# A change to a kernel

A Trainium2 kernel in Tile. Each change is traced through the code before it is run; then its result is given, and at the end why.

## The inputs

From the reference program:

~~~python
D_MODEL = 1024
BATCH = 1
SEQ = 1024
DEPTH = 2
DEC_BATCH = 8
DEC_SEQ = 8
PAST_LEN = 512
PAGE_SIZE = 128
N_META = 16
N_A_LAYERS = DEPTH // 2
N_B_LAYERS = DEPTH - N_A_LAYERS
H_A = 8
DK_A = D_MODEL // (2 * H_A)
DV_A = D_MODEL // H_A
CHUNK_A = 64
GATE_CAP = 15.0
H_B = 16
DH_B = D_MODEL // H_B
Q_BLOCK = 128
D_FF = -(-8 * D_MODEL // (3 * 256)) * 256
EPS = 1e-6
kernel_name = 'fox_mlstm_yoco_step'
_drawn_inputs = setup_inputs
def setup_inputs(seed: int = 0) -> dict:
    key = jax.random.key(seed)
    ks = jax.random.split(key, 32)
    f32 = jnp.float32
    n_pages = PAST_LEN // PAGE_SIZE
    n_phys = (DEC_BATCH * n_pages * 5) // 4
    HK, HV, HD = H_A * DK_A, H_A * DV_A, H_B * DH_B
    def nrm(k, shape, scale=1.0):
        return jax.random.normal(k, shape, f32) * scale
    def gain(k, shape):
        return 1.0 + 0.05 * jax.random.normal(k, shape, f32)
    page_table = jax.random.permutation(ks[8], n_phys)[:DEC_BATCH * n_pages].reshape(DEC_BATCH, n_pages).astype(jnp.int32)
    return {
        'x_prompt': nrm(ks[0], (BATCH, SEQ, D_MODEL)),
        'x_sample': nrm(ks[1], (DEC_BATCH, DEC_SEQ, D_MODEL)),
        'state_C': nrm(ks[2], (N_A_LAYERS, DEC_BATCH, H_A, DK_A, DV_A), 0.5),
        'state_n': nrm(ks[3], (N_A_LAYERS, DEC_BATCH, H_A, DK_A), 0.5),
        'state_m': nrm(ks[4], (N_A_LAYERS, DEC_BATCH, H_A)),
        'cache_k': nrm(ks[5], (n_phys, PAGE_SIZE, H_B, DH_B)),
        'cache_v': nrm(ks[6], (n_phys, PAGE_SIZE, H_B, DH_B)),
        'cache_logf': jax.nn.log_sigmoid(3.0 + nrm(ks[7], (n_phys, PAGE_SIZE, H_B))),
        'page_table': page_table,
        'meta_tokens': nrm(ks[9], (N_META, D_MODEL)),
        'norm_a': gain(ks[10], (N_A_LAYERS, D_MODEL)),
        'w_in_a': nrm(ks[11], (N_A_LAYERS, D_MODEL, 2 * HK + 2 * HV + 2 * H_A), D_MODEL ** -0.5),
        'b_ig_a': nrm(ks[12], (N_A_LAYERS, H_A), 0.5),
        'b_fg_a': 3.0 + nrm(ks[13], (N_A_LAYERS, H_A), 0.5),
        'mh_norm_a': gain(ks[14], (N_A_LAYERS, H_A, DV_A)),
        'w_out_a': nrm(ks[15], (N_A_LAYERS, HV, D_MODEL), HV ** -0.5),
        'norm_kv': gain(ks[16], (D_MODEL,)),
        'w_kvf': nrm(ks[17], (D_MODEL, 2 * HD + H_B), D_MODEL ** -0.5),
        'b_fg_b': 3.0 + nrm(ks[18], (H_B,), 0.5),
        'k_norm_b': gain(ks[19], (DH_B,)),
        'norm_b': gain(ks[20], (N_B_LAYERS, D_MODEL)),
        'w_qo_b': nrm(ks[21], (N_B_LAYERS, D_MODEL, HD + D_MODEL), D_MODEL ** -0.5),
        'q_norm_b': gain(ks[22], (N_B_LAYERS, DH_B)),
        'w_out_b': nrm(ks[23], (N_B_LAYERS, HD, D_MODEL), HD ** -0.5),
        'norm_ffn': gain(ks[24], (DEPTH, D_MODEL)),
        'w_gate_up': nrm(ks[25], (DEPTH, D_MODEL, 2 * D_FF), D_MODEL ** -0.5),
        'w_down': nrm(ks[26], (DEPTH, D_FF, D_MODEL), D_FF ** -0.5),
        'norm_final': gain(ks[27], (D_MODEL,)),
    }
def setup_inputs(seed=0):
    import zlib
    import numpy as np
    out = dict(_drawn_inputs(seed))
    spreads = {}
    factors = {'cache_logf': 2.945, 'norm_b': 8.0, 'q_norm_b': 8.0}
    for name, (base, spread) in spreads.items():
        noise = np.random.default_rng([zlib.crc32(name.encode()), seed]).standard_normal(out[name].shape)
        drawn = base * np.exp(spread * noise) if base else spread * noise
        out[name] = __import__('jax').numpy.asarray(drawn.astype(out[name].dtype))
    for name, factor in factors.items():
        out[name] = (out[name] * factor).astype(out[name].dtype)
    return out
~~~

## The kernel

This version passes the check below. Parts that the changes do not touch are left out, as marked.

~~~python
from contextlib import ExitStack
import concourse.bass as bass
import concourse.tile as tile
from concourse import mybir
from concourse.masks import make_identity
F32 = mybir.dt.float32
F32R = mybir.dt.float32r
I32 = mybir.dt.int32
AF = mybir.ActivationFunctionType
ALU = mybir.AluOpType
AX = mybir.AxisListType
PSUM = bass.MemoryType.PSUM
DRAM = bass.MemoryType.DRAM
P = 128
D = 1024
KT = D // P
# ... lines 17 to 23 left out
TT = [(0, T0)] + [(T0 + P * i, T0 + P * (i + 1)) for i in range(SEQ // P)]
NT = len(TT)
GRP = [(0, 1, 2), (3, 4, 5), (6, 7, 8)]
TS = [(TT[g[0]][0], TT[g[-1]][1]) for g in GRP]
SL = max(b - a for a, b in TS)
HA, DK, DV = 8, 64, 128
HB, DH = 16, 64
DFF = 2816
NF = DFF // P
PAGE, NPG = 128, 4
PAST = PAGE * NPG
# ... lines 35 to 37 left out
G_A, G_F, G_KV, G_B, G_FIN, G_MH = 0, 8, 24, 32, 40, 48
NG = 56
LOW = (7, 8, 9, 6)
BLOCKS = ((17, 15, 18, 10), (8, 2, 9, 13), (12, 1, 5, 4), (14, 0, 11, 7), (6, 3))
SAME = {16: 4, 19: 14}
STAGED = (15, 18, 10, 2, 9, 13, 12, 1, 5, 4, 6, 14, 0, 11)
SINGLE = {17: (1, 1), 8: (0, 0), 7: (1, 3), 3: (0, 2)}
SUMS = ((10, (0, 1), (0, 2), -1), (13, 10, (1, 1), -1), (15, 13, (1, 2), 1), (18, (0, 0), (1, 1), 1),
        (2, (0, 0), (1, 0), -1), (9, 2, (1, 3), 1), (12, (1, 0), (1, 3), -1), (1, 10, 12, 1),
        ((5, 4), 1), (11, 9, (0, 3), -1), (0, (0, 1), (1, 1), -1), ((6, 14), 0))
# ... lines 48 to 71 stand in the diff
        (15, 1, ((1, 1, -1),), None, True), (0, -1, ((1, 2, -1),), (1, 2), False),
        (6, 1, ((1, 2, 1),), None, True), (7, -1, ((0, 2, -1),), (0, 2), False))
class PairWeights:
    def __init__(self, net, w, slots, H):
        self.net, self.w, self.H, self.slots = net, w, H, slots
        self.both = [(slots[2 + g], slots[LOW[g]]) for g in range(4)]
        self.at = {r: (g, i) for g, b in enumerate(BLOCKS) for i, r in enumerate(b)}
    def raw(self, x, f, k, n=1):
        at, o = (self.slots[f], 0) if x < 2 else (self.H[x % 2], f * KT * P)
        o += k * 2 * P
        return at[:, o : o + n * 2 * P]
    def load(self, x):
        c0 = x % 2 * DFF + x // 2 * 2 * P
        for f in range(2):
            self.net.nc.sync.dma_start(self.raw(x, f, 0, 4).rearrange("p (k n) -> p k n", k=KT),
# ... lines 87 to 91 left out
    def place(self, r, n=1, low=True):
        g, i = self.at[r]
        return self.both[g][low][:, i * 2 * P : (i + n) * 2 * P]
# ... lines 95 to 104 left out
    def sums(self, x, part=slice(None)):
# ... lines 106 to 114 left out
    def split(self, x, g):
        runs = []
        for r in BLOCKS[g]:
            at = self.staged(r) if r in STAGED else None
            if at and runs and runs[-1][2] and runs[-1][2][0] is at[0] and runs[-1][2][1] + runs[-1][1] == at[1]:
                runs[-1][1] += 1
            else:
                runs.append([r, 1, at])
        for r, n, _ in runs:
            src = self.source(x, r, n)
            self.net.split(src, self.place(r, n, False), self.place(r, n))
    def part(self, r):
        return [self.place(SAME.get(r, r), 1, low).rearrange("p (k n) -> p k n", k=2) for low in (False, True)]
class Mix:
    def __init__(self, net, H, g, pp):
        self.net, self.nc, self.H, self.g, self.pp = net, net.nc, H, g, pp
# ... lines 131 to 133 left out
    def add(self, o, a, b, pool=False):
        (self.nc.gpsimd if pool else self.nc.vector).tensor_tensor(out=o, in0=a, in1=b, op=ALU.add)
    def sub(self, o, a, b, pool=False):
        (self.nc.gpsimd if pool else self.nc.vector).tensor_tensor(out=o, in0=a, in1=b, op=ALU.subtract)
# ... lines 138 to 171 left out
    def places(self, at, rs):
# ... lines 173 to 228 left out
class Net:
    def __init__(self, ctx, tc, I, O):
        self.ctx, self.tc, self.nc, self.I, self.O = ctx, tc, tc.nc, I, O
        self.n = 0
    def pool(self, name, bufs=1, **kw):
        if kw.get("space") is not DRAM:
            kw.setdefault("reuse_waits", "tile")
        return self.tc.tile_pool(name=name, bufs=bufs, **kw)
    def uid(self, s):
        self.n += 1
        return f"{s}_{self.n}"
# ... lines 240 to 245 left out
        nc, I = self.nc, self.I
        c = self.ctx.enter_context(self.pool("const"))
        self.dram = self.ctx.enter_context(self.tc.tile_pool(name="scr", bufs=1, space=DRAM))
# ... lines 249 to 270 left out
        self.wp = ctx.enter_context(self.pool(self.uid("wpool"), **(side or {"side": "right"})))
# ... lines 272 to 309 left out
    def split(self, src, hi, lo):
        self.nc.scalar.copy(hi, src)
        self.nc.vector.tensor_tensor(out=lo, in0=src, in1=hi.bitcast(F32), op=ALU.subtract)
# ... lines 313 to 346 left out
    def tm_proj(self, pieces, g, pp, tag, bufs, evac, then=None, halves=None, only=None):
        n = sum(p.shape[1] for p in pieces)
        halves = halves or [self.tm_half(pieces, g, z) for z in range(2)]
        for i, (t0, t1) in enumerate(TT):
            if only is not None and i != only:
                continue
            m = t1 - t0
            ps = pp.tile([P, 512], F32, name=self.uid("tmps"), tag=tag, bufs=bufs)
            for k in range(KT):
                wh, wl = halves[k // 4]
                xh, xl = self.x_tile(i, k)
                self.mm3(ps[:m, :n], xh, xl, wh[:, k % 4, :], wl[:, k % 4, :], k == 0, k == KT - 1)
            evac(i, m, ps)
            if then and i % 3 == 2:
                then(i // 3)
    def add_sq(self, H, t, m, sp, x, late=KT - 1):
        nc = self.nc
        t0, t1 = TS[t]
# ... lines 365 to 373 left out
    def norm_x(self, H, t, g, sp, pp, inplace=False, psum=False):
        nc = self.nc
        t0, t1 = TS[t]
# ... lines 377 to 405 left out
    def run(self):
        nc, tc, I, O, ctx = self.nc, self.tc, self.I, self.O, self.ctx
# ... lines 408 to 410 left out
        self.wmin = 0
        self.slots = None
        self.spare = []
        self.comb = {}
        cy, cb = ExitStack(), ExitStack()
        with ExitStack() as c1:
            self.xp = c1.enter_context(self.pool("x"))
            with ExitStack() as c2:
# ... lines 419 to 423 left out
                H = [v[:, : KT * SL].rearrange("p (k n) -> p k n", k=KT) for v in vt]
# ... lines 425 to 434 left out
                slots[x] = wp.tile([P, n], F32R, name=self.uid("slot"))
# ... lines 436 to 438 left out
            H = [hp.tile([P, KT, SL], F32, name=f"Ht{t}") for t in range(3)]
            self.mlp(H, I["w_out_b"][0], 1, early=(cw, slots, ws))
    def mlp(self, H, w, l, heads=None, cb=None, early=None):
        nc = self.nc
        E = mybir.EngineType
        fixed, order = ExitStack(), ExitStack()
        self.sums = {}
        full = H
        H = [h[:, :, : t1 - t0] for h, (t0, t1) in zip(full, TS)]
        flat = [h.rearrange("p k n -> p (k n)") for h in full]
        with self.pool(self.uid("nsp")) as sp, self.pool(self.uid("npp"), bufs=2, space=PSUM) as pn:
# ... lines 450 to 465 left out
            if cb:
                cw = cb
                wp = cw.enter_context(self.pool(self.uid("slots"), side="right"))
                slots = {x: wp.tile([P, self.wmin], F32 if x < 2 else F32R, name=self.uid("slot")) for x in range(10)}
            else:
                cw, slots, ws = early
                wp = cw.enter_context(self.pool(self.uid("slots"), side="right"))
                for x in (4, 9, 5, 6):
                    slots[x] = wp.tile([P, KT * P], F32R, name=self.uid("slot"))
            with ExitStack() as c:
# ... lines 476 to 478 left out
                wp = c.enter_context(self.pool(self.uid("wo")))
# ... lines 480 to 487 left out
                for m in range(len(ws), KT):
                    cut = lambda a: a[:, : KT * P].rearrange("p (k n) -> p k n", k=KT)
                    if cb:
                        raw = cut(slots[m % 3 - 1]) if m % 3 else wp.tile([P, KT, P], F32, name=self.uid("woraw"), tag="raw", bufs=1)
                    else:
                        raw = cut(slots[1 - m % 2])
# ... lines 494 to 518 left out
                weights = PairWeights(self, self.I["w_gate_up"][l], slots, flat)
                mix = Mix(self, full, G_F + 8 * l, pn)
                pad = lambda: nc.gpsimd.memset(full[0][:, :, TS[0][1] :], 0.0)
                if heads:
# ... lines 523 to 533 left out
                    for t, m in ((0, 3), (1, 0), (1, 1), (0, 4), (1, 2), (0, 5), (1, 3), (0, 6), (1, 4), (0, 7), (1, 5),
# ... lines 535 to 541 left out
                        elif t and m > 4:
                            for _ in range(3):
                                next(run, None)
                    for _ in run:
                        pass
                else:
# ... lines 548 to 550 left out
                    run = mix.zero()
                    weights.load(0)
                    for m in range(KT):
                        unit(1, m, m)
                        next(run, None)
                        if m > 4:
                            next(run, None)
                    for _ in run:
# ... lines 559 to 565 stand in the diff
                    if x != 6:
# ... lines 567 to 572 stand in the diff
                        weights.load(1)
                    if x in (5, 7):
                        weights.plain_split(1, (x - 5) // 2)
                for _ in run:
                    pass
                self.slots = slots
            with cw if not cb else ExitStack():
                def each(t, m, x):
                    if cb or t < 2 or x < KT - 2:
# ... lines 582 to 585 left out
                        if x == KT - 1:
                            nc.vector.tensor_tensor(out=self.sums[t], in0=self.sums[t], in1=self.sq(0)[:, :n], op=ALU.add)
                if cb:
# ... lines 589 to 597 stand in the diff
        setattr(cls, f.__name__, f)
        return f
    return deco
@_add(Net)
def load_x(self, sq, split):
    nc, I = self.nc, self.I
    with self.pool("lx", bufs=2) as lp, self.pool("lxp", bufs=2, space=PSUM) as pp:
# ... lines 605 to 616 left out
            r = lp.tile([P, 2], F32, name="r0", bufs=3)
# ... lines 618 to 635 left out
        for i, (t0, t1) in enumerate(TT):
# ... lines 637 to 656 left out
            ahead = i + (2 if i > 1 else 1)
# ... lines 658 to 688 left out
def phase_a(self, vt):
    nc, I, O = self.nc, self.I, self.O
    E = mybir.EngineType
# ... lines 692 to 696 left out
    with ExitStack() as c3:
# ... lines 698 to 710 left out
        with ExitStack() as cw, self.pool("ppA0", bufs=4, space=PSUM) as pp:
            self.wpools(cw, 3, 4)
            def part(c):
                c0 = 2 * HA * DK + 256 * c
                def evac(i, m, ps):
                    nc.scalar.copy(v(i)[:m, 2 * c : 2 * c + 2, :DV], ps[:m, :256].rearrange("p (h d) -> p h d", h=2))
                    if c == 3:
                        nc.scalar.copy(gates[:m, i, :], ps[:m, 256:272])
                return [w_in[:, c0 : c0 + 256]] + ([w_in[:, 3072:3088]] if c == 3 else []), evac
            with self.tc.manual_schedule(engines={E.PE, E.DVE, E.Activation}):
                cols, evac = part(3)
                held, ahead = [], []
                for i in self.load_x(v(NT - 1)[:, :, :DV], lambda z: held.append(self.tm_half(cols, None, z))):
                    if i > 5 and len(ahead) < 2:
                        ahead.append(self.tm_half(part(0)[0], None, i - 6))
                    if i > 1:
# ... lines 727 to 739 stand in the diff
        self.cache_prep()
        def qk_evict(m, t, ps):
# ... lines 742 to 746 left out
        def qk_out():
            for m in range(8):
                wh, wl = self.load_w([w_in[:, m * P : (m + 1) * P]])
                for t in (0, 1):
                    n = TS[t][1] - TS[t][0]
                    ps = pp.tile([P, 512], F32, name=self.uid("mmA"), tag="mmA")
                    self.fm_cols(ps[:, :n], wh, wl, t)
                    qk_evict(m, t, ps)
                    yield
# ... lines 756 to 768 left out
        def rest_out():
# ... lines 770 to 776 left out
            for x, (_, m, ts, evict) in enumerate(plan):
                wh, wl = ws.pop(0)
# ... lines 779 to 792 left out
        def heads(pp, tag, op, deep):
            ready, behind = [], []
            todo = [(t, h) for t in (0, 1, 2) for h in left[t]]
            def ahead():
# ... lines 797 to 807 left out
            def gate(t):
# ... lines 809 to 814 left out
                part = self.gate_head(t, left[t].pop(0), v, ready.pop(0)[0], pp, tag)
# ... lines 816 to 829 left out
def cache_prep(self):
    nc, I = self.nc, self.I
# ... lines 832 to 834 left out
    with self.pool("cp") as sp, self.pool("cpp", space=PSUM) as pp:
# ... lines 836 to 842 left out
        cs = sp.tile([P, PAST], F32, name="cs")
        lt = sp.tile([P, PAST], F32, name="csl")
        on = sp.tile([P, PAST], F32, name="cso")
# ... lines 846 to 855 left out
def rec_prep(self, kp, gates, rp, pp):
    nc, I, O = self.nc, self.I, self.O
    tm, den, ssq = self.fin
    if True:
# ... lines 860 to 901 left out
        if True:
# ... lines 903 to 956 left out
            for i0, i1 in ((0, 1), (1, 5), (5, NT)):
                ps = pp.tile([P, 4, 104], F32, name=self.uid("tps"), tag="r")
                L = TT[i0][1] - TT[i0][0]
# ... lines 960 to 971 left out
    nc, I, O = self.nc, self.I, self.O
# ... lines 973 to 976 left out
        for _ in range(n):
# ... lines 978 to 983 left out
    E = mybir.EngineType
# ... lines 985 to 987 left out
        r0 = cr.enter_context(self.pool("rec0"))
# ... lines 989 to 1068 left out
def chunk_load(self, i, rp, pp, kp, C, v, qkD, eD, wD, tm, eb=None):
    nc = self.nc
    t0, t1 = TT[i]
    L = t1 - t0
# ... lines 1073 to 1079 left out
    loads = [(qk[:, :, :L], qkD[:, :, t0:t1].rearrange("m p t -> p m t"))]
# ... lines 1081 to 1088 left out
    nc, I = self.nc, self.I
# ... lines 1090 to 1107 left out
def chunk_decay(self, i, R, tm, mask):
    nc = self.nc
    L = TT[i][1] - TT[i][0]
# ... lines 1111 to 1116 left out
def chunk_scores(self, i, R, rp, pp, kp, C, v, qkD, eD, wD, tm, f):
    nc = self.nc
    L = TT[i][1] - TT[i][0]
# ... lines 1120 to 1166 left out
def chunk_out(self, i, R, rp, pp, kp, C, v, qkD, eD, wD, tm, den, ssq, f, sp=None, exp=None):
    nc = self.nc
    L = TT[i][1] - TT[i][0]
    Cp = C[(i + 1) % 2]
    at, qw = R["eb"], R["qw"]
# ... lines 1172 to 1225 left out
def squares(self, i, rp, v, ssq, junk=None):
    L = TT[i][1] - TT[i][0]
# ... lines 1228 to 1232 left out
def first_states(self, R, sp, pp, v, wcS, bm, f):
# ... lines 1234 to 1247 left out
    L = T0
    for y, hx in R["nps"]:
        nc.gpsimd.tensor_copy(v(0)[:L, hx, :DV], y[:L])
    for _ in R["squares"]():
# ... lines 1252 to 1266 left out
def norm_heads(self, t, v, rp):
# ... lines 1268 to 1283 left out
    def part(x, i):
        L = TT[i][1] - TT[i][0]
        nc.vector.tensor_tensor(
            out=v(i)[:L, :, :DV], in0=v(i)[:L, :, :DV], in1=f[:L, x, :].unsqueeze(2).broadcast_to([L, HA, DV]),
            op=ALU.mult)
    parts = [lambda x=x, i=i: part(x, i) for x, i in enumerate(GRP[t])]
    if t == 2:
        self.late = parts
        yield
    for p in parts:
        p()
        yield
@_add(Net)
def gate_head(self, t, h, v, og, pp, tag):
# ... lines 1298 to 1303 left out
        t0, t1 = TT[i]
        nc.tensor.transpose(ps[:, t0 - g0 : t1 - g0], v(i)[: t1 - t0, h, :DV], self.ident[: t1 - t0, : t1 - t0])
    y = og[:, :n]
    nc.vector.scalar_tensor_tensor(out=y, in0=ps[:, :n], scalar=self.gain[:, G_MH + h : G_MH + h + 1], in1=y,
# ... lines 1308 to 1314 stand in the diff
    wd = I["w_down"][l]
    size = [b - a for a, b in TS]
    width = {"s1": 0, "s5": 0, "n10": 0, "n20": 0, "n21": 1}
    hT = {x: self.dram.tile([P, 7, size[x[1] if isinstance(x, tuple) else width.get(x, 2)]], F32, name=self.uid(f"hT{l}"))
          for x in (*{y for z in FIRST.values() for y in z}, *MINUS.values())}
    hT.update({t: self.dram.tile([P, 1, n], F32, name=f"hT{l}_{t}") for t, n in enumerate(size)})
    cg = ExitStack()
    with self.pool(f"fs{l}") as fp, self.pool(f"ffnp{l}", space=PSUM) as pp:
        fs0 = fp.tile([P, SL], F32, name=f"fs{l}")
        fp = cg.enter_context(self.pool(f"ffn{l}"))
        Tx = {x: tuple(fp.tile([P, 4, SL], F32R, name=f"T{l}_{x}{s}") for s in "hl") for x in (2, 1, 4)}
        more = [tuple(fp.tile([P, 2, SL], F32R, name=f"U{l}_{r}{s}") for s in "hl") for r in (9, 6)]
        weights.both.append(tuple(fp.tile([P, 4 * P], F32R, name=f"wl{l}{s}") for s in "hl"))
        col = lambda h, o: flat[h][:, o : o + SL]
        fs = {"s1": (self.ns[:, 0], col(2, 4 * SL)), "c15": (col(0, 6 * SL), col(2, 5 * SL)),
              "s2": (self.ns[:, 1], col(2, 6 * SL)), "e": (fs0, col(2, 7 * SL)), "t4": (col(1, 6 * SL), self.nr),
              "v2": (col(1, 7 * SL), col(0, 7 * SL))}
        turn = {"s2": "v2", "v2": "e", "e": "t4", "t4": "s2"}
        bank = lambda nm, tag: pp.tile([P, 512], F32, name=self.uid(nm), tag=tag, bufs=2 if tag == "f" else 4)
        tt = nc.vector.tensor_tensor
        add = lambda o, i, j: tt(out=o, in0=i, in1=j, op=ALU.add)
        sub = lambda o, i, j: tt(out=o, in0=i, in1=j, op=ALU.subtract)
        keep = {}
        negs = []
# ... lines 1339 to 1345 stand in the diff
                return h_put(o, t, 0)
# ... lines 1347 to 1356 stand in the diff
            n = min(hT[x].shape[2], hT[y].shape[2])
            nc.gpsimd.dma_start(hT[x][:, a:b, :n], hT[y][:, a:b, :n], accum_op=ALU.add)
        class Unit:
            def __init__(u, x):
                u.odd, u.f, u.b, u.c = x % 2, x // 2 * 2, {}, {}
                u.at = {}
                for c in fs:
# ... lines 1364 to 1366 left out
                    u.at[c] = fs[o][x % 2]
            def p(u, r, b):
                n = size[0] if r in PURE else SL
                new = b not in u.b
                if new:
                    u.b[b] = bank(f"m{b}", "f" if b in (1, 3) else "d")
                w, x = weights.part(r), mix.X[r]
# ... lines 1374 to 1377 left out
            def copy(u, c, b, n=SL):
                if c not in u.c:
                    u.c[c] = u.at[c]
                nc.scalar.copy(u.c[c][:, :n], u.b[b][:, :n])
            def mark(u, c, f, i, j, n=SL):
                g = lambda z: (u.b[z] if isinstance(z, int) else u.c[z])[:, :n]
                if c not in u.c:
                    u.c[c] = u.at[c]
                f(u.c[c][:, :n], g(i), g(j))
            def out(u, c, i, t):
# ... lines 1388 to 1394 stand in the diff
            def steps(u, v):
                z = size[0]
                u.p(17, 0)
                u.copy("s1", 0)
# ... lines 1399 to 1401 left out
                u.copy("c15", 2, z)
# ... lines 1403 to 1407 left out
                yield
# ... lines 1409 to 1457 left out
        wide = lambda a: a.rearrange("p k n -> p (k n)")
        steps = []
# ... lines 1460 to 1470 left out
        place = {x: [] for x in ("raw", "wh", "wl", "tmp", "xh", "xl")}
        wraw, wother, wpart, xraw, xpart = {}, {}, {}, {}, {}
        def w_load(e=nc.sync):
# ... lines 1474 to 1481 left out
            def get(t, z, k, j, n, o=0, d=wd):
                z, r = (slice(512 * z, 512 * z + 512), (7 * k + j) * P) if d is wd else (slice(0, 512), j * P)
                e.dma_start(t[:, o : o + n], d[r : r + n * P, z].rearrange("(k p) n -> p k n", p=P))
            js = [j for j in ts if j < 7]
            if js:
                if p in RAW:
                    get(w, *RAW[p], js[0], len(js))
                elif src:
                    wother[i] = place["raw"].pop(0)
                    get(w, *src[0], js[0], len(js))
                    get(wother[i], *src[1], js[0], len(js))
                else:
                    get(w, 0, 0, js[0], len(js), 0, self.comb[l][p])
            if len(js) < len(ts):
                get(w, last[0], 3, 0, 1, len(js))
            return True
        def w_sub(i):
# ... lines 1499 to 1505 stand in the diff
                n = len(steps[i][2])
                wpart[i] = [place[x].pop(0) for x in ("wh", "wl")]
                self.split(wraw[i][:, :n], *(t[:, :n] for t in wpart[i]))
                place["raw"].append(wraw[i])
        def x_load(e=nc.sync):
            i = len(xraw)
            if i == len(steps) or not place["tmp"]:
                return False
            p, _, ts, last, n, *_ = steps[i]
            xraw[i] = place["tmp"].pop(0)
# ... lines 1516 to 1537 left out
        def h_load(t, a, b):
            nc.gpsimd.dma_start(H[t][:, a:b], self.hD[:, a:b, TS[t][0] : TS[t][1]])
# ... lines 1540 to 1544 left out
        spare = ((self.ns[:, 1], fs0), (self.ns[:, 0], self.nr), (self.ns[:, 1], fs0))
        def direct(x, t):
            n, ends = size[t], []
            for f in range(2):
# ... lines 1549 to 1563 left out
                ends.append(evict)
# ... lines 1565 to 1571 left out
        m.sub(y(0, 1), y(0, 1), y(1, 1))
        m.sub(y(1, 1), y(1, 1), y(3, 0))
        m.cast(18, y(0, 1), -1.0)
        m.cast(6, y(1, 1))
        m.root(2)
        for evict in ends:
# ... lines 1578 to 1583 stand in the diff
            if i:
                m.rest_block(2, ks[i - 1])
            if i == 2:
                ends[0]()
        m.rest_block(2, last)
        ends[1]()
# ... lines 1590 to 1595 stand in the diff
        m.sub(y(1, 0), y(1, 0), y(1, 2))
        m.cast(10, y(1, 0))
# ... lines 1598 to 1600 left out
        m.sub(y(0, 0), y(0, 0), y(0, 2))
        m.cast(9, y(0, 0), -1.0)
        m.sub(y(2, 0), y(2, 0), y(1, 2))
        m.cast(13, y(2, 0), -1.0)
        m.rest(10, y(1, 0))
        m.sub(y(2, 2), y(0, 0), y(3, 2))
        m.add(y(3, 2), y(2, 0), y(3, 2))
        m.rest(9, y(0, 0), -1.0)
        m.rest(13, y(2, 0), -1.0)
# ... lines 1610 to 1615 stand in the diff
        m.cast(12, y(2, 1), -1.0)
        m.sub(y(0, 1), y(0, 1), y(1, 2))
        weights.sums(2)
        m.rest(8, y(1, 1))
        m.rest(12, y(2, 1), -1.0)
# ... lines 1621 to 1626 stand in the diff
        ends = direct(1, 2)
        m.cast(17, y(0, 1))
# ... lines 1629 to 1632 left out
        weights.load(3)
        weights.split(2, 1)
        ends[0]()
        m.rest(19, y(3, 1))
        weights.split(2, 4)
        weights.split(2, 2)
        ends[1]()
        weights.sums(3, slice(0, 9))
        u = Unit(2)
        for g, _ in enumerate(u.steps(None)):
            if g == 0:
                weights.split(2, 3)
            if g == 1:
                m.cast(7, y(2, 2), -1.0)
                m.rest(7, y(2, 2), -1.0)
                weights.split(3, 0)
                weights.sums(3, slice(9, None))
                weights.load(4)
            if g == 2:
                weights.split(3, 1)
                m.cast(3, y(3, 2), -1.0)
                m.rest(3, y(3, 2), -1.0)
# ... lines 1655 to 1660 stand in the diff
            for x in range(3, NF - 1):
                u = Unit(x)
                for g, _ in enumerate(u.steps(v)):
                    if g < 3:
                        if g < 2:
                            weights.split(x, 3 + g)
                        weights.split(x + 1, g)
                    if g == 1:
                        weights.sums(x + 1, slice(9, None))
                        if x + 2 < NF:
                            weights.load(x + 2)
                    if g == 2:
                        for y in ACCUMULATE.get(x, ()):
                            h_add(*y)
# ... lines 1675 to 1682 stand in the diff
            u = Unit(NF - 1)
            for g, _ in enumerate(u.steps(v)):
                if g < 2:
                    weights.split(NF - 1, 3 + g)
# ... lines 1687 to 1706 stand in the diff
                return r[-1].rearrange("p k n -> p (k n)")[:, : 2 * SL].rearrange("p (k n) -> p k n", k=2)
            self.ny = ny
# ... lines 1709 to 1717 left out
            for _ in tail:
                pass
# ... lines 1720 to 1727 stand in the diff
                x_load()
            w_sub(2)
# ... lines 1730 to 1737 stand in the diff
                    fin = fin()
                norms = after(t) if after else end(fin, pp, t)
            def evict(ev):
                for m in range(4):
                    for z, t, f in ev:
                        h = H[t][:, 4 * z + m]
                        tt(out=h, in0=h, in1=acc[m][:, : size[t]], op=ALU.add if f > 0 else ALU.subtract)
                for z, t, f in ev:
                    gone[z, t] = gone.get((z, t), 0) + 1
                    if gone[z, t] == sum(e[:2] == (z, t) for d in DOWN for e in d[2]):
                        x0 = 4 * ((1 - z, t) in gone and gone[1 - z, t] < 0)
                        gone[z, t] = -1
                        pend.extend(lambda t=t, m=4 * z + m, x=x0 + m: each(t, m, x) for m in range(4))
                        if x0 and t < 2:
                            pend.append(lambda t=t: ends(t))
            for i, (p, s, ts, last, n, lead, ev) in enumerate(steps):
# ... lines 1754 to 1760 stand in the diff
                            nc.tensor.matmul(acc[m][:, :c], w[a][:, k, m * P : m * P + P], x[b][:, k, :c],
                                             start=lead and k == q == 0, stop=k == len(ts) - 1 and q == 2,
                                             skip_group_check=True)
                for y, r in zip(("wh", "wl", "xh", "xl"), (*w, *x)):
                    place[y].append(r)
                if ev and (len(ts) == 1 or i == len(steps) - 1):
# ... lines 1767 to 1770 left out
                while len(wraw) <= i + 8 and w_load():
                    pass
                while len(xraw) <= i + 8 and x_load():
                    pass
                if ev and len(ts) == 2 and i < len(steps) - 1:
# ... lines 1776 to 1787 stand in the diff
                    if pend:
                        pend.pop(0)()
            if after:
                end(dp, pp, after(2))
            else:
# ... lines 1793 to 1819 stand in the diff
    return g
@_add(Net)
def final(self, H, t, gr, sp, pools):
    nc, O = self.nc, self.O
    pp, pn = pools
# ... lines 1825 to 1830 left out
    tiles = [(x, i, TT[i][0], TT[i][1]) for x, i in enumerate(GRP[t])]
# ... lines 1832 to 1834 left out
    for x, i, t0, t1 in tiles:
        L = t1 - t0
        for g in range(2):
# ... lines 1838 to 1852 left out
            for xx, gg in (((0, 0), (0, 1)) if x == 0 else ((x, g),)):
                _, ii, a, b = tiles[xx]
                L = b - a
# ... lines 1856 to 1865 left out
def first_values(self, fp, pp, norm):
    nc = self.nc
    self.value_scratch()
    halves = self.vhalves
    for t in range(3):
        vs = self.ny(f"vf{t}").rearrange("p k t -> p (k t)").rearrange("p (i d) -> p i d", i=3)
        for x, i in enumerate(GRP[t]):
            m = TT[i][1] - TT[i][0]
            ps = pp.tile([P, 512], F32, name=self.uid("tmps"), tag="f", bufs=2)
            for k in range(KT):
                wh, wl = halves[k // 4]
# ... lines 1877 to 1883 left out
def first_weights(self, z):
# ... lines 1885 to 1893 left out
def value_rows(self, t, i0, cs):
    O = self.O
    n = t.shape[1]
    flat = lambda a: a.rearrange("t h d -> t (h d)")
# ... lines 1898 to 1905 left out
def phase_b(self, ys, w7, cb):
    nc, I, O = self.nc, self.I, self.O
# ... lines 1908 to 1916 left out
    with self.pool("fb", bufs=2) as fp, self.pool("fbp", bufs=2, space=PSUM) as pp:
# ... lines 1918 to 1930 left out
        flat = lambda a: a.rearrange("t h d -> t (h d)")
        for c in (3, 1, 2):
            vs = fp.tile([P, NT, 256], F32, name=f"vst{c}", tag="vst")
            def evac(i, m, ps):
# ... lines 1935 to 1938 left out
            cs = slice(256 * c, 256 * c + 256)
# ... lines 1940 to 1949 left out
        for w, g, gi, dst in ((wkv, G_KV, 0, self.kD), (wqo, G_B, 1, self.qD)):
            gcol = gc[:, gi : gi + 1]
            for c in range(4):
                raw = fp.tile([P, NT, 256], F32, name=self.uid("raw"), tag="raw")
# ... lines 1954 to 1956 left out
                def evac(i, m, ps):
# ... lines 1958 to 1962 left out
                def turn(q, v4, c=c, raw=raw, gi=gi, gcol=gcol, dst=dst):
                    for hp in range(2):
# ... lines 1965 to 1980 left out
                        if q == 0:
                            st = ys[:, f] if gi else fp.tile([P, T0], F32, name=self.uid("bst"), tag="bst")
                            nc.vector.tensor_scalar(out=st, in0=ps[:, :T0], scalar1=gcol, scalar2=None, op0=ALU.mult)
                            if gi == 0:
                                nc.gpsimd.dma_start(self.kS[f], st)
                    if gi == 0:
                        nc.gpsimd.tensor_tensor(out=v4, in0=v4, in1=gn.unsqueeze(1).broadcast_to([P, 12, DH]),
                                                op=ALU.mult)
                    if gi == 0 and q == 2:
                        out_rows(raw, flat(O["p_k"][0]), flat(O["s_k"].rearrange("b t h d -> (b t) h d")),
                                 slice(256 * c, 256 * c + 256))
                def then(q, raw=raw, ss=ss, turn=turn):
# ... lines 1993 to 1995 left out
                    v4 = raw[:, qs, :].rearrange("p i (h d) -> p (i h) d", d=DH)
                    nc.vector.tensor_tensor(out=v4, in0=v4, in1=ss[:, qs, :].rearrange(
                        "p i h -> p (i h)").unsqueeze(2).broadcast_to([P, 12, DH]), op=ALU.mult)
# ... lines 1999 to 2009 stand in the diff
        n = TS[0][1]
        ps = pp.tile([P, 512], F32, name="og0ps", tag="b", bufs=4)
        self.fm_cols(ps[:, :n], *w0, 0)
        behind.pop()()
        for x in range(2):
            s = fp.tile([P, NT, 256], F32, name=f"og0s{x}", tag="vst").rearrange("p i d -> p (i d)")[:, 1900 : 1900 + n]
# ... lines 2016 to 2019 left out
    with self.pool("spp") as sp, self.pool("sp2", bufs=2) as s2, self.pool("gb", bufs=3) as fp, \
            self.pool("spps", bufs=2, space=PSUM) as pp:
        def gates():
            for m in range(7):
                if m == 4:
                    self.w7 = gate(7, keep=w7)
                wh, wl = gate(m) if m else w0
# ... lines 2027 to 2039 left out
        with self.tc.manual_schedule(engines={mybir.EngineType.PE}):
# ... lines 2041 to 2043 left out
    self.wmin = 0
    self.slots = None
@_add(Net)
def forget(self, lf):
    nc, I, O = self.nc, self.I, self.O
# ... lines 2049 to 2066 left out
        on = fp.tile([HB, NP], F32, name="onB")
# ... lines 2068 to 2078 left out
def softmax_rows(self, pool, s, n, mx, cq, tag, bufs=3, divide=True):
    nc = self.nc
    L = s.shape[0]
# ... lines 2082 to 2091 left out
    nc, I, O = self.nc, self.I, self.O
# ... lines 2093 to 2096 left out
    on = sp.tile([P, NQ], F32, name="cson")
# ... lines 2098 to 2149 left out
def load_page(self, sk, b, part=range(NPG)):
# ... lines 2151 to 2159 left out
    nc, I, O = self.nc, self.I, self.O
# ... lines 2161 to 2169 left out
        for _ in range(n):
# ... lines 2171 to 2255 left out
    early = [s2.tile([P, 8, PAGE], F32, name=f"kT0{n}", tag="kT") for n in range(2)]
# ... lines 2257 to 2336 left out
    for _ in fill:
# ... lines 2338 to 2577 left out
        E = mybir.EngineType
        with tc.manual_schedule(engines={E.PE, E.DVE, E.Activation, E.Pool}):
# ... lines 2580 to 2661 left out
    arrays, I, O = {}, {}, {}
# ... lines 2663 to 2665 left out
        I[name] = nc.dram_tensor(f"in_{name}", a.shape, _mybir.dt.from_np(a.dtype), kind="ExternalInput").ap()
# ... lines 2667 to 2672 left out
~~~

## The check

Each version is built for the chip and then run in the instruction-level simulator with its race detector on. The run must end, and the outputs must be finite and agree with the reference within bounds. A version can fail by a data race, a semaphore race, a deadlock, NaN or inf, wrong values, a read of memory that it has not written, or a refusal by the build. The simulator fills memory that was never written with NaN and refuses most reads of bytes that still belong to an earlier tile. Tile gives a tile its slot at its first write; tiles of one tag take their slots in the order in which the code first writes them, while other ready work may be reordered; a deadlock over slots is found when the kernel is built.

## Change 1, to the kernel above

~~~diff
--- before.py
+++ after.py
@@ -48,24 +48,27 @@
 PURE = (15, 2, 11, 0)
 RAW = {1: (0, 0), 3: (0, 2), 5: (1, 0), 6: (1, 1)}
 SOURCE = {4: ((0, 1), (0, 2)), 15: ((1, 1), (1, 2))}
-PAIRS = ((2, 0, 0, 1), (12, 1, 0, 2), (7, 0, 1, 3), (9, 4, 3, 4))
+COMBINED = ((2, (0, 0), None), (11, (0, 2), None), (12, (1, 0), None), (2, None, (0, 1)), (7, (0, 1), None),
+            (11, None, (1, 2)), (9, (0, 2), None), (8, 2, None), (12, None, (1, 2)), (13, 11, None), (8, None, (1, 1)),
+            (7, None, (1, 1)), (13, None, (1, 0)), (10, 8, None), (14, 13, None), (9, None, (1, 1)), (10, None, (1, 0)),
+            (14, None, (0, 0)))
 ACTS = {1: ("s1", 1), 2: ((1, 0), 1), 3: ("s3", 1), 4: ((1, 1), 1), 5: ("s5", 1), 6: ("s6", 1), 7: ("s7", -1),
         8: ("s8", 1), 9: ("s9", 1), 10: ((0, 2), 1), 11: ("s11", -1), 12: ((2, 0), 1), 13: ("s13", 1), 14: ((0, 1), 1),
         15: ((2, 2), 1)}
 FIRST = {(0, 0): ("s1", "s5"), (0, 1): ((0, 1), "s13", "s11"), (0, 2): ((0, 2), "s8"), (1, 0): ((1, 0),),
          (1, 1): ((1, 1), "s3", "s9"), (1, 2): ("s6",), (2, 0): ((2, 0),), (2, 1): ((2, 1),), (2, 2): ((2, 2),)}
 MINUS = {(1, 0): "n10", (1, 2): "s7", (2, 0): "n20", (2, 1): "n21"}
-LATER = (("s5", "n20"), ("s13", (2, 0)), ("s3", (2, 0)), ("s3", (2, 1)), ("s11", "n21"), ("s11", (2, 2)), ("s9", (2, 2)),
+LATER = (("s5", "n20"), ("s13", (2, 0)), ("s3", (2, 0)), ("s11", "n21"), ("s9", (2, 2)), ("s3", (2, 1)), ("s11", (2, 2)),
          ("s6", (2, 2)))
-ACCUMULATE = {9: (("s1", (0, 1), 0, 4), ("s1", (0, 1), 4, 7)), 11: (("s5", (0, 2), 0, 4), ("s5", (0, 2), 4, 7)),
-              15: (("s8", (1, 0), 0, 4), ("s8", (1, 0), 4, 7), ("s6", (1, 0), 0, 4)),
-              16: (("s6", (1, 0), 4, 7), ("s7", (0, 2), 0, 4), ("s7", (0, 2), 4, 7)),
-              17: (("s7", (1, 1), 0, 4), ("s7", (1, 1), 4, 7)), 18: (("s1", "n10", 0, 4), ("s1", "n10", 4, 7)),
+ACCUMULATE = {9: (("s1", (0, 1), 0, 4), ("s5", (0, 2), 0, 4)), 11: (("s1", (0, 1), 4, 7), ("s5", (0, 2), 4, 7)),
+              15: (("s8", (1, 0), 0, 4), ("s6", (1, 0), 0, 4), ("s8", (1, 0), 4, 7)),
+              16: (("s6", (1, 0), 4, 7), ("s7", (0, 2), 0, 4), ("s1", "n10", 0, 4)),
+              17: (("s7", (0, 2), 4, 7), ("s7", (1, 1), 0, 4)), 18: (("s1", "n10", 4, 7), ("s7", (1, 1), 4, 7)),
               19: tuple((a, b, 0, 4) for a, b in LATER[:4]), 20: tuple((a, b, 0, 4) for a, b in LATER[4:])}
-DOWN = ((12, 1, ((1, 0, 1), (1, 1, -1)), None, True), (14, 1, ((0, 1, 1),), None, False),
+DOWN = ((2, 1, ((0, 0, 1),), None, True), (8, -1, ((0, 2, -1),), None, False), (10, 1, ((1, 2, 1),), None, False),
+        (5, -1, ((1, 0, -1),), (1, 0), False),
+        (12, 1, ((1, 0, 1), (1, 1, -1)), None, True), (14, 1, ((0, 1, 1),), None, False),
         (1, -1, ((0, 0, -1),), (0, 0), False),
-        (2, 1, ((0, 0, 1),), None, True), (8, -1, ((0, 2, -1),), None, False), (10, 1, ((1, 2, 1),), None, False),
-        (5, -1, ((1, 0, -1),), (1, 0), False),
         (13, 1, ((0, 0, 1),), None, True), (3, -1, ((0, 1, -1),), None, False), (11, 1, ((1, 1, 1),), (1, 1), False),
         (4, 1, ((0, 2, 1),), None, True), (0, 1, ((0, 1, 1),), (0, 1), False),
         (9, 1, ((0, 2, 1), (1, 1, 1)), None, True),
@@ -559,7 +562,8 @@
                         pass
                 run = mix.one()
                 fixed.close()
-                order.enter_context(self.tc.manual_schedule(engines={E.PE, E.DVE, E.Activation}))
+                order.enter_context(self.tc.manual_schedule(engines={E.PE, E.DVE, E.Activation, E.Pool}))
+                comb = self.combine(l)
                 rows = (4, 5, 6, 7, 0, 1, 2, 3) if cb else range(KT)
                 for x, m in enumerate(rows):
                     unit(2, m, x)
@@ -567,6 +571,8 @@
                         next(run, None)
                     if x > 1:
                         mix.gained(2, rows[x - 2])
+                    if x in (1, 5):
+                        next(comb)
                     if x in (2, 3):
                         weights.plain_split(0, x - 2)
                     if x == 3:
@@ -589,9 +595,9 @@
                     def after(t):
                         nc.gpsimd.dma_start(self.hD[:, :, TS[t][0] : TS[t][1]], H[t])
                         return self.norm_x(H, t, None, sp, pn, psum=t < 2)
-                    self.ffn(H, flat, l, weights, order, mix, each, after, self.first_values, cw, cb, self.first_weights)
+                    self.ffn(H, flat, l, weights, order, mix, comb, each, after, self.first_values, cb, self.first_weights)
                 else:
-                    self.ffn(H, flat, l, weights, order, mix, each, None,
+                    self.ffn(H, flat, l, weights, order, mix, comb, each, None,
                              lambda fin, pp, last: self.final(H, last, fin, sp, (pp, pn)), cw)
 def _add(cls):
     def deco(f):
@@ -727,13 +733,9 @@
                         self.tm_proj(cols, None, pp, "mm0", 4, evac, halves=held, only=i - 2)
                 for i in (NT - 2, NT - 1):
                     self.tm_proj(cols, None, pp, "mm0", 4, evac, halves=held, only=i)
-            with self.pool("wcA") as wc:
-                for c in range(3):
-                    cols, evac = part(c)
-                    for j in ((0, 1, 2), (3, 4), (5, 6))[c]:
-                        self.combine(0, j, lambda x: wc.tile([P, 512], F32, name=self.uid("wc"), tag=f"wc{x}",
-                                                             bufs=2 if isinstance(x, tuple) else 1))
-                    self.tm_proj(cols, None, pp, "mm0", 4, evac, halves=None if c else ahead)
+            for c in range(3):
+                cols, evac = part(c)
+                self.tm_proj(cols, None, pp, "mm0", 4, evac, halves=None if c else ahead)
         pp = c3.enter_context(self.pool("ppA", bufs=2, space=PSUM))
         cq = ExitStack()
         self.wpools(cq, 2, 3, side="left")
@@ -1308,7 +1310,7 @@
                                    op0=ALU.mult, op1=ALU.mult)
     return lambda: self.split(y, yh[:, h, :], yl[:, h, :])
 @_add(Net)
-def ffn(self, H, flat, l, weights, order, mix, each, after, end, cw, cb=None, early=None):
+def ffn(self, H, flat, l, weights, order, mix, comb, each, after, end, cw, early=None):
     nc, I = self.nc, self.I
     E = mybir.EngineType
     fixed = lambda *e: self.tc.manual_schedule(engines={E.PE, *e})
@@ -1339,7 +1341,7 @@
         def h_put(o, x, j):
             n = min(hT[x].shape[2], o.shape[1])
             nc.sync.dma_start(hT[x][:, j, :n], o[:, :n])
-        def h_out(o, f, t):
+        def h_out(o, f, t, c=None):
             o = o[:, : size[t]]
             k, j = divmod(f, 7)
             if k == 3:
@@ -1347,10 +1349,11 @@
             for x in FIRST[k, t]:
                 h_put(o, x, j)
             if (k, t) in MINUS:
-                negs.append((o, MINUS[k, t], j))
-        def h_minus():
-            while negs:
-                o, x, j = negs.pop(0)
+                negs.append((c, o, MINUS[k, t], j))
+        def h_minus(cs):
+            for y in [y for y in negs if y[0] in cs]:
+                negs.remove(y)
+                _, o, x, j = y
                 nc.scalar.activation(o, o, AF.Copy, scale=-1.0)
                 h_put(o, x, j)
         def h_add(x, y, a, b):
@@ -1388,7 +1391,7 @@
                 o, n = u.c[c], size[t]
                 if u.odd:
                     tt(out=o[:, :n], in0=o[:, :n], in1=keep[t, i][:, :n], op=ALU.mult)
-                    h_out(o, u.f + i, t)
+                    h_out(o, u.f + i, t, c)
                 else:
                     nc.scalar.activation(o[:, :n], o[:, :n], AF.Silu)
                     keep[t, i] = o
@@ -1499,7 +1502,7 @@
             if i in wother:
                 n = len(steps[i][2])
                 a, b = (t[:, :n] for t in (wraw[i], wother[i]))
-                nc.gpsimd.tensor_tensor(out=a, in0=a, in1=b, op=ALU.subtract)
+                sub(a, a, b)
                 place["raw"].append(wother.pop(i))
         def w_split(i):
             if i < len(steps):
@@ -1578,6 +1581,7 @@
             evict()
         m.inverse(2)
         ends = direct(1, 0)
+        next(comb)
         for i, k in enumerate(ks):
             (m.scaled if k == last else m.times)(2, k)
             m.cast_block(2, k)
@@ -1590,6 +1594,7 @@
         m.rest(18, y(0, 1), -1.0)
         m.rest(6, y(1, 1))
         ends = direct(0, 1)
+        next(comb)
         m.cast(2, pure(0))
         m.cast(0, pure(2))
         m.sub(y(3, 2), y(3, 2), y(2, 2))
@@ -1610,6 +1615,7 @@
         ends[1]()
         weights.load(2)
         ends = direct(0, 2)
+        next(comb)
         m.sub(y(1, 1), y(0, 1), y(0, 2))
         m.cast(8, y(1, 1))
         m.sub(y(2, 1), y(2, 1), y(0, 2))
@@ -1621,6 +1627,7 @@
         for evict in ends:
             evict()
         ends = direct(1, 1)
+        next(comb)
         weights.split(2, 0)
         for evict in ends:
             evict()
@@ -1655,6 +1662,8 @@
             if g == 3:
                 weights.split(3, 2)
                 weights.sums(4, slice(0, 9))
+            if g % 2:
+                next(comb)
         order.close()
         with fixed(E.Pool):
             v = u
@@ -1675,8 +1684,10 @@
                     if g == 3:
                         if x + 2 < NF:
                             weights.sums(x + 2, slice(0, 9))
-                        if x % 2 == 0:
-                            h_minus()
+                    if x % 2 == 0 and g != 2:
+                        h_minus((("s1", "v2"), ("t4", "c15"), (), ("s2", "e"))[g])
+                    if g == 3:
+                        next(comb, None)
                 v = u
         dn = ExitStack()
         with fixed(E.DVE, E.Activation, E.Pool, E.SP):
@@ -1687,20 +1698,29 @@
             tail = u.tail()
             next(tail)
             cg.close()
-            cw.close()
+            if not early:
+                cw.close()
             dp = dn.enter_context(self.pool(f"dn{l}"))
             kinds = {"r": ("raw", 4 * P, F32), "w": ("wh", 4 * P, F32R), "v": ("wl", 4 * P, F32R), "t": ("tmp", SL, F32),
                      "x": ("xh", SL, F32R), "y": ("xl", SL, F32R)}
             got = {}
-            for x in ("x0 y0 x1 y1 x3 y3 x4 y4 t0 t1 x2 y2 r0 r1 r2 w3 w0 v0 " + (
-                    "w1 v1 w2 v3 t2 t3 v2 w4 v4" if cb else "t2 w4 v3 w1 v1 w2 v2 v4 t3")).split():
+            for x in ("x0 y0 x1 y1 x3 y3 x4 y4 t0 t1 x2 y2 r2 w3 v3 t2" if early else
+                      "x0 y0 x1 y1 x3 y3 x4 y4 t0 t1 x2 y2 r0 r1 r2 w3 w0 v0 t2 w4 v3 w1 v1 w2 v2 v4 t3").split():
                 nm, n, dt = kinds[x[0]]
                 got[nm, int(x[1])] = dp.tile([P, 2, n], dt, name=self.uid(f"dn{l}{nm}"))
+            if early:
+                view = lambda y: self.slots[y][:, : KT * P].rearrange("p (k n) -> p k n", k=2)
+                for x in range(2):
+                    got["raw", x] = view(x)
+                for x, y in ((0, 0), (1, 1), (2, 2), (4, 3)):
+                    got["wh", x], got["wl", x] = view(2 + y), view(LOW[y])
             for nm, x in sorted(got):
                 place[nm].append(got[nm, x])
             x0, x1, x2 = ([wide(x) for x in self.new_x(t)] for t in range(3))
             self.sq = lambda x: x2[1].bitcast(F32)[:, x % 2 * SL : x % 2 * SL + SL]
-            ring = {"n": list(place["raw"]), "v": list(place["tmp"][:3])}
+            ring = {"n": place["raw"][:3], "v": place["tmp"][:3]}
+            if early:
+                ring = {"n": [got["raw", 2], got["tmp", 0]], "v": [got["tmp", 1], got["tmp", 2]]}
             def ny(nm):
                 r = ring[nm[0]]
                 r.append(r.pop(0))
@@ -1720,8 +1740,8 @@
             cols = lambda x, n, at: x.bitcast(F32)[:, at : at + 2 * n].rearrange("p (k n) -> p k n", k=2)
             place["raw"] += [cols(x2[0], 4 * P, y * KT * P) for y in range(3)]
             place["tmp"] += [cols(x2[1], SL, 2 * SL * (y + 1)) for y in range(3)]
-            h_load(0, 4, 8)
-            h_load(1, 4, 8)
+            h_load(0, 0, 4)
+            h_load(2, 0, 4)
             w_split(2)
             x_split(2)
             while len(wraw) < 7 and w_load():
@@ -1730,8 +1750,10 @@
             fin = None if after else lambda: self.final_setup(x0[1].bitcast(F32)[:, :D])
             part = lambda x: x.bitcast(F32)[:, : 7 * SL]
             self.outs = dict(enumerate((part(x0[0]), part(x1[0]), part(x1[1]))))
-            loads = {0: h_minus, 2: lambda: h_load(1, 0, 4), 4: lambda: h_load(0, 0, 4), 10: lambda: h_load(2, 0, 8)}
+            loads = {0: lambda: h_minus(fs), 3: lambda: h_load(2, 4, 8), 6: lambda: h_load(0, 4, 8),
+                     9: lambda: h_load(1, 4, 8), 12: lambda: h_load(1, 0, 4)}
             acc, pend, norms, gone = {}, [], iter(()), {}
+            banks = 0
             def ends(t):
                 nonlocal norms, fin
                 if fin and t == 0:
@@ -1754,7 +1776,8 @@
                 w, x = wpart[i], xpart[i]
                 for m in range(4):
                     if lead:
-                        acc[m] = bank("dps", "d")
+                        acc[m] = bank("dps", "d" if banks % 6 < 4 else "f")
+                        banks += 1
                     for k in range(len(ts)):
                         for q, (a, b) in enumerate(((0, 0), (0, 1), (1, 0))):
                             c = SL if lead and k == q == 0 else n
@@ -1776,12 +1799,12 @@
                     evict(ev)
                 if i in loads:
                     loads[i]()
-                if 4 <= i < 12:
-                    h_add(*LATER[i - 4], 4, 7)
+                if i in (1, *range(4, 18, 2)):
+                    h_add(*LATER[i // 2 - (i > 1)], 4, 7)
                 if early and i in (len(steps) - 3, len(steps) - 2):
-                    y = len(steps) - 1 - i
                     self.spare = [[wide(place[x].pop(0)) for x in ("raw", "wh", "wl")]]
-                    early(2 - y)
+                    print("spare", [(k) for k, v in got.items() if any(v is y for y in ())], [str(y)[:80] for y in self.spare[0]])
+                    early(i - len(steps) + 3)
                 for _ in range(2 if p in (6, 7) else 1):
                     next(norms, None)
                 for _ in range(99 if i == len(steps) - 1 else 2):
@@ -1793,27 +1816,18 @@
                 for _ in end(fin, pp, 2):
                     pass
             dn.close()
-    if cb:
-        wp = cb.enter_context(self.pool(self.uid("slots"), side="right"))
-        self.slots = {x: wp.tile([P, self.wmin], F32 if x < 2 else F32R, name=self.uid("slot")) for x in range(10)}
-        self.slot = 0
-@_add(Net)
-def combine(self, l, j, place):
-    nc, w = self.nc, self.I["w_down"][l]
-    comb = self.comb.setdefault(l, {})
-    if not comb:
-        comb.update({p: self.dram.tile([7 * P, 512], F32, name=f"wc{l}_{p}") for p in (2, 7, 8, 9, 10, 11, 12, 13, 14)})
-    t = {}
-    for z, k in ((0, 1), (1, 1), (0, 2), (1, 0), (1, 2), (0, 0)):
-        t[z, k] = place((z, k))
-        r = (7 * k + j) * P
-        nc.gpsimd.dma_start(t[z, k], w[r : r + P, 512 * z : 512 * z + 512])
-    for p, a, b, at in ((7, (0, 1), (1, 1), 0), (9, (0, 2), (1, 1), 0), (2, (0, 0), (0, 1), (0, 1)), (8, 2, (1, 1), (1, 1)),
-                        (11, (0, 2), (1, 2), (0, 2)), (12, (1, 0), (1, 2), (1, 2)), (10, 8, (1, 0), (0, 1)),
-                        (13, 11, (1, 0), (1, 0)), (14, 13, (0, 0), (0, 0))):
-        t[p] = t[at] if at else place(p)
-        nc.vector.tensor_tensor(out=t[p], in0=t[a], in1=t[b], op=ALU.add)
-        nc.gpsimd.dma_start(comb[p][j * P : j * P + P], t[p])
+@_add(Net)
+def combine(self, l):
+    e, w = self.nc.gpsimd, self.I["w_down"][l]
+    half = lambda z, k: w[7 * k * P : 7 * k * P + 7 * P, 512 * z : 512 * z + 512]
+    comb = self.comb[l] = {}
+    for p, a, b in COMBINED:
+        if a is not None:
+            comb[p] = self.dram.tile([7 * P, 512], F32, name=f"wc{l}_{p}")
+            e.dma_start(comb[p], half(*a) if isinstance(a, tuple) else comb[a])
+        else:
+            e.dma_start(comb[p], half(*b), accum_op=ALU.add)
+        yield
 @_add(Net)
 def final_setup(self, g):
     self.nc.scalar.dma_start(g, self.I["norm_final"].partition_broadcast(P))
@@ -1999,11 +2013,6 @@
                     if behind:
                         behind.pop()()
                     behind.append(lambda: turn(q, v4))
-                if 4 * gi + c < 7:
-                    wide = [fp.tile([P, NT, 256], F32, name=self.uid("wcv"), tag="vst").rearrange("p i d -> p (i d)")
-                            for _ in range(2)]
-                    places = [y[:, z * 512 : z * 512 + 512] for y in wide for z in range(4)]
-                    self.combine(1, 4 * gi + c, lambda x: places.pop())
                 self.tm_proj([w[:, 256 * c : 256 * c + 256]], g, pp, "b", 4, evac, then)
         gate = lambda m, **kw: self.load_w([wqo[:, D + m * P : D + (m + 1) * P]], G_B, **kw)
         w0 = gate(0)
~~~

### Trace

1. The diff in order:
 - Tables: `COMBINED` replaces `PAIRS`; `LATER`, `ACCUMULATE`, `DOWN` are reordered.
 - `mlp`: `E.Pool` joins the ordered engines; `comb = self.combine(l)` is advanced at x = 1 and 5.
 - Calls of `ffn`: `comb` added, `cb` passed as `cw`.
 - `phase_a`, `phase_b`: the old combine and its staging tiles go.
 - `h_out`/`h_minus`: entries carry the column name `c`.
 - `w_sub`: Pool subtract becomes a DVE `sub`.
 - `next(comb)` in the mixing part and the unit loop.
 - Down part: slots stay open under `early` and serve as `raw`/`wh`/`wl`; new rings; new `h_load` times; `acc` rotates over tags "d" and "f"; new `h_add` steps; a `print`.
 - The tail that reopened slots and set `self.slot` goes; `combine` is now DRAM-to-DRAM DMA.

2. Do the combined weights equal the old ones? Running `COMBINED`: 2 = (0,0)+(0,1); 7 = (0,1)+(1,1); 9 = (0,2)+(1,1); 11 = (0,2)+(1,2); 12 = (1,0)+(1,2). Entry 8 copies 2 after its addition and gains (1,1). Entry 13 copies 11 after (1,2) and gains (1,0). Entry 10 copies 8 after (1,1) and gains (1,0). Entry 14 copies 13 after (1,0) and gains (0,0). All nine match the removed table, sum for sum.

3. Are all 18 entries issued before `w_load` reads `self.comb[l][p]`? Calls: 2 in the rows loop, 4 beside `direct`, 2 at g = 1 and 3 of Unit 2, making 8. The loop x = 3..20 adds one each at g == 3, so entry 18 falls at x = 12. Down reads come after x = 20. The bare `next(comb)` calls never pass 18, and later ones have a default.

4. Are the accumulating DMAs legal and ordered? The Trainium skill (DMA page) allows accumulate only from GpSimd; `e = self.nc.gpsimd`. It warns that an accumulate beside another access of the same bytes loses data unless the earlier DMA's semaphore is waited for. `comb[p]` are Tile DRAM tiles, and Tile tracks RAW, WAR and WAW on them, so `e.dma_start(comb[p], ..., accum_op=ALU.add)` waits for the copy into the same tile. Each destination element is named once: [896, 512] against an 896 by 512 window. The names `wc{l}_{p}` differ per layer.

5. Does Pool in fixed order close a cycle? PE, DVE, Activation and Pool all follow the traced order, so a Pool instruction waits only on earlier ones. The combine DMAs touch DRAM only and take no SBUF slot.

6. `h_minus`: can an entry be missed? Groups at g = 0, 1, 3 hold s1, v2, t4, c15, s2, e, which are all six keys of `fs`; unit 21's entries go by `h_minus(fs)` at i = 0. `direct` gives `c=None`, but its f is 0 or 1, so k = 0, and no `MINUS` key starts with 0. Whether each `out` of the previous unit precedes its group lies in left-out `steps` lines.

7. Are negated or accumulated rows complete when used? n10, j < 7, comes from units up to 13 and is negated by x = 14; the adds are at 16 and 18. n20 and n21, j < 4, come from units 15 and 17, negated at 16 and 18; their add is at 19. (1,0) is whole after 13, and is added at 15. `h_add` late trips: i = 1 gives index 0, 4 gives 1, 6 gives 2, 16 gives 7, so all eight are issued. Taking four steps to a full product, s5 is steps 12 to 15; x loads run to i + 8, so step 14 loads at i = 6, after the add at i = 1. s13 is near step 28, with its add at 4; the rest are later still.

8. Are residual blocks loaded before `evict`? H[0] and H[2] blocks 0-3 load up front, for the products 2 and 8. H[2] 4-7 at i = 3 serves product 10 (step 11). H[0] 4-7 at 6 serves product 5 (step 15). H[1] 4-7 at 9 serves product 12; H[1] 0-3 at 12 serves product 14. The odd-unit negation columns that lie in `H` are `col(2, 4*SL)` onward and `col(0, 7*SL)`; both loads now follow `h_minus(fs)` at i = 0.

9. Space under `early`. With SL = 384, an inferred value, freed by `cg`: Tx 6·6,144 = 36,864, U 4·3,072 = 12,288, wl 2·2,048 = 4,096, total 53,248 bytes. New `dn`: ten x/y of 3,072 = 30,720; r2 4,096; w3, v3 8,192; three tmp 9,216; total 52,224 bytes. It fits in what was freed, slots still open.

10. Slot views: [P, 1024] as [P, 2, 512]; slots 0 and 1 are F32 for `raw`, 2 to 5 and 7, 8, 9, 6 are F32R for `wh`, `wl`. May the tail still read weights there? The old code closed `cw` at this very line, so likely no later instruction named these tiles; earlier reads are WAR dependencies. Later phase_b writes hit the same tiles and are tracked too.

11. Rings under `early`: "n" has two tiles of at least 768 columns, "v" two. `first_values` takes "v" three times, so the third reuses the first, whose reads are traced earlier. Other users are left out. The `print` only formats strings.

12. PSUM: `acc` takes tags by count modulo 6. Leads are 2, 12, 13, 4, 9, 15, 6. Groups: d×4; f f d d; d d f f; d×4; f f d d; d d f f; d×4. Each reused bank was evicted before in trace order. Could another user of "f" ask for a bank while `acc` holds both? `first_values` does so only after the last step. `final(... (pp, pn))` for t = 0 begins soon after product 13, while the third group holds both "f" banks; if it writes "f" there, PE order makes a cycle. Its tile lines are left out, so this stays open.

13. `self.slot = 0` is gone and no printed line reads `self.slot`; the reader, if any, is left out. The `ffn` parameters match both calls, and no `cb` remains in the printed `ffn`.

14. Weighing: no printed line shows a fault. The riskiest new access is the accumulate chain into `comb`, closed by Tile's tracking of DRAM tiles. The main residual doubt is a slot deadlock on tag "f" in `final`; next comes `self.slot`. The forecast is a pass, with a deadlock as the likeliest alternative.

Verdict before the run: it passes the check (chance of passing: 57 in 100).

### Result

The version deadlocked.

~~~text
DeadlockException: Deadlock detected!
Tile fin_1229_29537 (needed by I-29538, InstMatmult from kernel.py::1855) is waiting for a slot of tag 'f' of pool 'ffnp1' (bufs=2); all of that tag's slots are held by dps_1225_29339, dps_1226_29343.
If the tiles on a line above must be live at the same time, raise bufs= for their tag or give some of them another tag.
  line 2678, in kernel: with tile.TileContext(nc) as tc:
~~~

## Trying a fix

Step 12: `fin_1229_29537` waits for tag 'f' of `ffnp1` (bufs=2), both held by `dps_1225_29339` and `dps_1226_29343`. The repair must keep 'f' free under `final`; rotation can stay where `early` is set, since `first_values` asks for 'f' only after the last step.

~~~diff
--- before.py
+++ after.py
@@ -1777,5 +1777,5 @@
                 for m in range(4):
                     if lead:
-                        acc[m] = bank("dps", "d" if banks % 6 < 4 else "f")
+                        acc[m] = bank("dps", "f" if early and banks % 6 > 3 else "d")
                         banks += 1
                     for k in range(len(ts)):
~~~

Without `early`, four accumulators per group take the four 'd' banks and are evicted before the next lead, as before the change, so `final` finds 'f' free. With `early` nothing changes, and the build likely got past that layer. No bank is added, so the 4 + 2 count stays. The remaining risk is a fault that the deadlock hid: the kept slots reused as `raw`, `wh` and `wl`, or the accumulate chain into `comb`. Chance of passing: 77 in 100.

The patched version passed the check.

The build now orders every instruction and the run meets the bounds; the patched version was not run on a chip. The patch cures the fault. It gives up the "f" rotation in layer 1, which the chain of products 12, 14 and 1 (banks 4 and 5) could keep, since its last `evict` comes before `ends(0)`. That `final` asks for "d" nowhere while a chain is open rested on left-out lines.

## Why change 1 failed

The rule comes from the message: a tile waits until a slot of its tag is free, and a chain's slots free only at its last `evict`, behind the chain's remaining matmuls. Pieces of `final` run between those matmuls through `next(norms, None)`, in the same PE order. Before the change, `bank("dps", "d")` left "f" to `final`.

On a chip. The build stops while the instructions are being ordered, so no program exists and nothing reaches a chip.

The trace in hindsight. Step 12 named the right cycle and left it open as unprinted; step 14 then forecast a pass. The printed code pointed further. The removed line put every accumulator in "d", whose four slots one chain fills, so a `final` running between steps and given `pp` had only "f" to use there: 2 "f", 4 "d" and at least 2 `pn` banks make all eight.

Step 5 said that under fixed order a Pool instruction waits only on earlier ones; a slot wait is on a release, which can come later in that order. The `self.slot` doubt of step 13 is no fault: the patched version also drops that line.

To carry over. When accumulators are moved onto a tag that a generator interleaved in the same fixed PE order may also use, list which tiles hold that tag at each resume, and check that a slot is free for each tile the generator then writes, or is freed by work issued earlier.
